# A change to a kernel

A Trainium2 kernel in raw Bass for eight cores. Each change is traced through the code before it is run; then its result is given, and at the end why.

## The inputs

From the reference program:

~~~python
D_MODEL = 1024
BATCH = 8
SEQ = 2048
DEPTH = 4
DEC_BATCH = 128
DEC_SEQ = 1
PAST_LEN = 16384
PAGE_SIZE = 128
CONV_WIDTH = D_MODEL // 2
CONV_HEADS = 8
CONV_K = 3
SSM_WIDTH = D_MODEL // 2
SSM_GROUP = 16
SSM_GROUPS = SSM_WIDTH // SSM_GROUP
SSM_STATE = 64
_FF_RAW = (8 * D_MODEL + 2) // 3
D_FF = ((_FF_RAW + 255) // 256) * 256
N_IN = 3 * CONV_WIDTH + SSM_WIDTH + 2 * D_MODEL
RMS_EPS = 1e-6
DT_MIN = 1e-3
DT_MAX = 1e-1
kernel_name = "gated_conv_s5_hybrid_step"
def setup_inputs(seed: int = 0) -> dict:
    key = jax.random.key(seed)
    ks = jax.random.split(key, 32)
    f32 = jnp.float32
    nrm = lambda k, s, sc: jax.random.normal(k, s, f32) * sc
    lam_im_base = jnp.pi * jnp.arange(SSM_STATE, dtype=f32)
    return {
        "x_prompt": nrm(ks[0], (BATCH, SEQ, D_MODEL), 1.0),
        "x_sample": nrm(ks[1], (DEC_BATCH, DEC_SEQ, D_MODEL), 1.0),
        "state_conv": nrm(ks[2], (DEPTH, DEC_BATCH, CONV_K - 1, CONV_WIDTH), 1.0),
        "state_ssm_re": nrm(ks[3], (DEPTH, DEC_BATCH, SSM_GROUPS, SSM_STATE), 0.5),
        "state_ssm_im": nrm(ks[4], (DEPTH, DEC_BATCH, SSM_GROUPS, SSM_STATE), 0.5),
        "norm1_g": 1.0 + nrm(ks[5], (DEPTH, D_MODEL), 0.02),
        "w_in": nrm(ks[6], (DEPTH, D_MODEL, N_IN), D_MODEL ** -0.5),
        "conv_w": nrm(ks[7], (DEPTH, CONV_K, CONV_WIDTH), CONV_K ** -0.5),
        "conv_b": nrm(ks[8], (DEPTH, CONV_WIDTH), 0.01),
        "ssm_lam_re": -0.5 + nrm(ks[9], (DEPTH, SSM_GROUPS, SSM_STATE), 0.01),
        "ssm_lam_im": lam_im_base + nrm(ks[10], (DEPTH, SSM_GROUPS, SSM_STATE), 0.01),
        "ssm_log_dt": jax.random.uniform(ks[11], (DEPTH, SSM_GROUPS), f32,
                                         math.log(DT_MIN), math.log(DT_MAX)),
        "ssm_b_re": nrm(ks[12], (DEPTH, SSM_GROUPS, SSM_STATE, SSM_GROUP), (2 * SSM_GROUP) ** -0.5),
        "ssm_b_im": nrm(ks[13], (DEPTH, SSM_GROUPS, SSM_STATE, SSM_GROUP), (2 * SSM_GROUP) ** -0.5),
        "ssm_c_re": nrm(ks[14], (DEPTH, SSM_GROUPS, SSM_GROUP, SSM_STATE), SSM_STATE ** -0.5),
        "ssm_c_im": nrm(ks[15], (DEPTH, SSM_GROUPS, SSM_GROUP, SSM_STATE), SSM_STATE ** -0.5),
        "ssm_d": nrm(ks[16], (DEPTH, SSM_WIDTH), 1.0),
        "w_glu": nrm(ks[17], (DEPTH, SSM_WIDTH, SSM_WIDTH), SSM_WIDTH ** -0.5),
        "b_glu": nrm(ks[18], (DEPTH, SSM_WIDTH), 0.01),
        "w_branch": nrm(ks[19], (DEPTH, CONV_WIDTH + SSM_WIDTH, D_MODEL), (D_MODEL // 2) ** -0.5),
        "w_out": nrm(ks[20], (DEPTH, D_MODEL, D_MODEL), (2 * DEPTH * D_MODEL) ** -0.5),
        "norm2_g": 1.0 + nrm(ks[21], (DEPTH, D_MODEL), 0.02),
        "w_gate_up": nrm(ks[22], (DEPTH, D_MODEL, 2 * D_FF), D_MODEL ** -0.5),
        "w_down": nrm(ks[23], (DEPTH, D_FF, D_MODEL), (2 * DEPTH * D_FF) ** -0.5),
        "final_g": 1.0 + nrm(ks[24], (D_MODEL,), 0.02),
    }
~~~

## The kernel

This version passes the check below. Parts that the changes do not touch are left out, as marked.

~~~python
import math
from contextlib import ExitStack
import numpy as np
import concourse.bass as bass
import concourse.mybir as mybir
from concourse.bass_utils import run_bass_kernel_spmd
F32 = mybir.dt.float32
BF16 = mybir.dt.bfloat16
ALU = mybir.AluOpType
AF = mybir.ActivationFunctionType
D = 1024
DEPTH = 4
NS = 16
CW = 512
DFF = 2816
T = 8
NCOL = 1040
EPS = 1e-6
PI = math.pi
SAMPLE_HALF = 1
PTB = {"n1": 0, "n2": 32, "fg": 64, "cw": 72, "cb": 120, "d": 136, "bg": 152}
NPT = 168
FFN_PASSES = ((0, 12), (12, 10))
PRE = {2: 3, 3: 2}
def unit_table(npj=1):
    u = []
    def win(tag, *c):
        u.append((tag, "w_in", 0, 8, list(c)))
# ... lines 29 to 50 left out
UNITS = unit_table()
ULEN = [kt * sum(n for _, n in cols) for (_, _, _, kt, cols) in UNITS]
UOFF = [sum(ULEN[:i]) for i in range(len(ULEN))]
WLEN = sum(ULEN)
class Op:
    __slots__ = ("eng", "fns", "deps", "needed", "val", "sem", "mode", "cost", "prio", "pos", "nbytes", "tab")
TABLE = {"Ln": 1, "Exp": 1, "Gelu": 2, "Sigmoid": 3, "Silu": 4, "Sin": 5}
class Sched:
    ENGS = ("pe", "act", "dve", "pool", "sp")
    def __init__(self):
        self.ops = []
        self.prog = {e: [] for e in self.ENGS}
        self.last_w = {}
        self.readers = {}
        self.last_dma = {}
        self.bias = 0
        self.cur = None
    def group(self):
        self.cur = "open"
    def endgroup(self):
        self.cur = None
    def op(self, eng, fn, reads=(), writes=(), deps=(), dma_sem=None, mode=None, cost=100.0, nbytes=0, tab=0, bias=0):
        d = list(deps)
        for k in reads:
            w = self.last_w.get(k)
            if w is not None:
                d.append(w)
        for k in writes:
            w = self.last_w.get(k)
            if w is not None:
                d.append(w)
            d.extend(self.readers.get(k, ()))
        if dma_sem is not None and dma_sem in self.last_dma:
            d.append(self.last_dma[dma_sem])
        if eng == "pe" and isinstance(self.cur, Op):
            o = self.cur
            assert o.mode == mode
            o.fns.append(fn)
            o.cost += cost
        else:
            o = Op()
            o.eng, o.fns, o.needed, o.val, o.sem = eng, [fn], False, None, dma_sem
            o.mode, o.cost, o.prio, o.nbytes, o.tab = mode, cost, len(self.ops) + self.bias + bias, nbytes, tab
            o.deps = {}
            o.pos = len(self.ops)
            self.ops.append(o)
            if eng == "pe" and self.cur == "open":
                self.cur = o
        for x in d:
            if x is not o:
                o.deps[x.pos] = x
        if dma_sem is not None:
            self.last_dma[dma_sem] = o
        for k in reads:
            self.readers.setdefault(k, []).append(o)
        for k in writes:
            self.last_w[k] = o
            self.readers[k] = []
        return o
    def users(self, keys):
        return [x for k in keys for x in self.readers.get(k, ())]
# ... lines 112 to 208 left out
    def runner(self, e, sems, dsems):
        def body(eng):
            for o in self.prog[e]:
                for x in o.deps:
                    eng.wait_ge(dsems[x.sem] if x.sem is not None else sems[x.eng], x.val)
                for fn in o.fns:
                    ins = fn(eng)
                if o.sem is not None:
                    ins.then_inc(dsems[o.sem], 16)
                elif o.needed:
                    ins.then_inc(sems[e], 1)
        return body
def heapq_push(h, x):
    h.append(x)
    i = len(h) - 1
    while i:
        p = (i - 1) >> 1
        if h[p] <= h[i]:
            break
        h[p], h[i] = h[i], h[p]
        i = p
# ... lines 230 to 246 left out
def build():
    nc = bass.Bass("TRN2", target_bir_lowering=False, dynamic_dma_scratch_size=4096)
    def din(name, shape):
        return nc.dram_tensor(name, list(shape), F32, kind="ExternalInput").ap()
    def dout(name, shape):
        return nc.dram_tensor(name, list(shape), F32, kind="ExternalOutput").ap()
# ... lines 253 to 268 left out
    chd = nc.dram_tensor("chd", [4, 4, 8, 4, 64], F32, kind="Internal").ap()
    es = ExitStack()
    def sb(name, shape, dt=F32):
        return es.enter_context(nc.sbuf_tensor(name, list(shape), dt))
    NSLOT = 6
    X = sb("X", [128, 8, NCOL])
    H = sb("H", [128, 8, NCOL], BF16)
    R = sb("R", [128, 16, NCOL], BF16)
    RING = sb("RING", [128, NSLOT, 2048], BF16)
    NSCR = 10
    SW = 520
    SCR = sb("SCR", [128, NSCR, SW])
    CIN = sb("CIN", [128, 256 + NCOL])
    TW = sb("TW", [128, 2, 16, 128])
    GS = sb("GS", [128, 2, 4, 128])
    HBF = sb("HBF", [128, 2, 2, 4, 129], BF16)
    WBF = sb("WBF", [128, 8, 2, 4, 128], BF16)
    CAF = sb("CAF", [128, 2, 9, 16, 32], BF16)
    KF = sb("KF", [128, 4, 8, 128], BF16)
    BXB = sb("BXB", [128, 2, 16, 32], BF16)
    PRS = sb("PRS", [128, 5, 512])
    AB = sb("AB", [128, 7, 64])
    HC = sb("HC", [128, DEPTH, 2, 16])
    HCR = sb("HCR", [128, 2, 4])
    CONVST = sb("CONVST", [128, DEPTH, 2, 4])
    PT = sb("PT", [128, NPT])
    IDF = sb("IDF", [128, 128])
    ONESB = sb("ONESB", [128, 128], BF16)
    MG2 = sb("MG2", [128, 2])
    EPSC = sb("EPSC", [128, 3])
    SST = sb("SST", [128, 2, 16, NS])
    SSTB = sb("SSTB", [128, 2, 16, NS], BF16)
    SNEW = sb("SNEW", [128, 2, 16, NS])
    SCV = sb("SCV", [128, 2, 4, NS])
    CINS = sb("CINS", [128, 4, NS])
    PS = es.enter_context(nc.psum_tensor("ps", [128, 8, 512], F32))
    NLD = 8
    NST = 8
    sems = {e: es.enter_context(nc.semaphore(f"s_{e}")) for e in Sched.ENGS}
    dsem_names = [f"w{i}" for i in range(NSLOT)] + [f"ld{i}" for i in range(NLD)] + [f"st{i}" for i in range(NST)]
    dsems = {k: es.enter_context(nc.semaphore(f"d_{k}")) for k in dsem_names}
    S = Sched()
    st = {"bank": 0, "nb": 6, "banks": list(range(7)), "scr": 0, "ld": 0, "st": 0}
    def bank():
        lst = st["banks"]
        st["bank"] = (st["bank"] + 1) % len(lst)
        return lst[st["bank"]]
    def scr(n=1):
        i = st["scr"]
        if i + n > NSCR:
            i = 0
        st["scr"] = (i + n) % NSCR
        return i
    def sk(i, n=1):
        return [("scr", i + t) for t in range(n)]
    def pk(*i):
        return [("prs", t) for t in i]
    def groups(c0, n):
        return range(c0 // 128, (c0 + n - 1) // 128 + 1)
    def gk(name, t, c0, n):
        return [(name, t, g) for g in groups(c0, n)]
    def numel(ap):
        m_ = 1
        for x_ in ap.shape[1:]:
            m_ *= x_
        return m_
    def load(out_ap, in_ap, writes, reads=(), deps=()):
        i = st["ld"]
        st["ld"] = (i + 1) % NLD
        return S.op("sp", lambda e: e.dma_start(out=out_ap, in_=in_ap), reads=reads, writes=writes, dma_sem=f"ld{i}",
                    deps=deps, cost=60.0, nbytes=512 * numel(out_ap))
    def store(out_ap, in_ap, reads, writes=()):
        i = st["st"]
        st["st"] = (i + 1) % NST
        return S.op("sp", lambda e: e.dma_start(out=out_ap, in_=in_ap), reads=reads, writes=writes, dma_sem=f"st{i}",
                    cost=60.0, nbytes=512 * numel(in_ap))
    def pmode(lhsT):
        def r_(v):
            return 32 if v <= 32 else (64 if v <= 64 else 128)
        return (r_(lhsT.shape[0]), r_(numel(lhsT)), str(lhsT.dtype))
    def mm(out, lhsT, rhs, start, stop, reads, writes, tag=0, bias=0, **kw):
        n = numel(rhs)
        cost = max(26.0, n * 0.23) if "tile_position" in kw else max(36.0, n / 2.4 + 1.0)
        return S.op("pe", lambda e: e.matmul(out, lhsT=lhsT, rhs=rhs, start=start, stop=stop, **kw),
                    reads=reads, writes=writes, mode=pmode(lhsT) + (tag,), cost=cost, bias=bias)
    def act(out, in_, func, reads, writes, bias_=0, **kw):
        return S.op("act", lambda e: e.activation(out=out, in_=in_, func=func, **kw), reads=reads, writes=writes,
                    cost=180.0 + 0.83 * numel(out), tab=TABLE.get(func.name, 0), bias=bias_)
    def vop(fn, out, reads, writes, bias=0, per=1.04):
        return S.op("dve", fn, reads=reads, writes=writes, cost=155.0 + per * numel(out), bias=bias)
    def tt(out, a, b, op, reads, writes, bias=0):
        return vop(lambda e: e.tensor_tensor(out=out, in0=a, in1=b, op=op), out, reads, writes, bias)
    def ts(out, a, s1, s2, op0, op1, reads, writes):
        return vop(lambda e: e.tensor_scalar(out=out, in0=a, scalar1=s1, scalar2=s2, op0=op0, op1=op1), out, reads, writes)
    def stt(out, a, s, b, op0, op1, reads, writes, bias=0):
        return vop(lambda e: e.scalar_tensor_tensor(out=out, in0=a, scalar=s, in1=b, op0=op0, op1=op1), out, reads, writes,
                   bias, 1.1)
    def cp(out, a, reads, writes):
        return vop(lambda e: e.tensor_copy(out, a), out, reads, writes)
    def bc(ap, dims, off=0):
        return bass.AP(ap.tensor, ap.offset + off, [list(ap.ap[0])] + [list(x) for x in dims])
    def pcol(name, idx):
        r = PTB[name] + idx
        return PT[:, r:r + 1]
    EVICT = -1000000
    LATER = 20000
    def blocks(half):
        if half == SAMPLE_HALF:
            return [(0, 384), (384, 384), (768, 256 + NS)]
        return [(0, 512), (512, 512)]
# ... lines 379 to 381 left out
    def issue_unit(deps=()):
        i = ust["issued"]
        if i >= len(seq):
            return
        _, l, ui = seq[i]
        slot = i % NSLOT
        o, n = UOFF[ui], ULEN[ui]
        S.op("pool", lambda e: e.dma_start(out=RING[:, slot, 0:n], in_=wseq[l, :, o:o + n]),
             writes=[("w", slot)], deps=deps, dma_sem=f"w{slot}", cost=600.0, nbytes=512 * n)
        ust["issued"] = i + 1
    class WU:
        pass
    def next_unit(tag):
        i = ust["next"]
        ui = seq[i][2]
        assert UNITS[ui][0] == tag, (tag, UNITS[ui])
        ust["next"] = i + 1
        w = WU()
        w.n = i
        w.slot = i % NSLOT
        w.kt = UNITS[ui][3]
        w.key = ("w", w.slot)
        w.v = RING[:, w.slot, 0:ULEN[ui]].rearrange("p (k c) -> p k c", k=w.kt)
        return w
    def done_unit(*ws):
        for w in ws:
            over.add(w.n)
        while ust["done"] in over:
            over.discard(ust["done"])
            ust["done"] += 1
            issue_unit()
    def memset(ap, v, writes):
        S.op("pool", lambda e: e.memset(ap, v), writes=writes, cost=100.0 + numel(ap))
    load(AB[:, 4:7, :], lam_in[:, :, :], ["AB"])
# ... lines 416 to 433 left out
        kk = pk(0, 1, 2)
# ... lines 435 to 437 left out
        dt, a, th, e1, x1, x2, c0, s0, c1, s1, den, nr, u1, u2 = (col(z) for z in range(3, 17))
# ... lines 439 to 443 left out
        act(s0, th, AF.Sin, kk, kk, scale=1.0 / 16.0)
# ... lines 445 to 488 left out
    def prep_g(l):
# ... lines 490 to 492 left out
        P = PRS[:, 3, :].rearrange("p (z x) -> p z x", z=2)
        Q = PRS[:, 4, :].rearrange("p (z x) -> p z x", z=2)
# ... lines 495 to 500 left out
        def swap(t):
            return bass.AP(t.tensor, t.offset + 256, [list(t.ap[0]), [-256, 2], [1, 256]])
        def cmul(dst, kd, src, ks, mr, mi, km):
            tt(P, src, mr, ALU.mult, ks + km + ["FFN0"], kP)
            yield
            tt(Q, swap(src), mi, ALU.mult, ks + km, kQ)
            yield
            tt(dst[:, 0, :], P[:, 0, :], Q[:, 0, :], ALU.subtract, kP + kQ, kd)
            yield
            tt(dst[:, 1, :], P[:, 1, :], Q[:, 1, :], ALU.add, kP + kQ, kd)
            yield
# ... lines 512 to 554 left out
        def v4(t):
            return t.rearrange("p z (q c) -> p z q c", q=16)
        def cmul_s(dst, kd, src, ks, zr, zi, conj=False):
            tt(v4(P), v4(src), cmr(zr), ALU.mult, ks + ["AB", "FFN0"], kP)
            yield
            sw = bass.AP(src.tensor, src.offset + 256, [list(src.ap[0]), [-256, 2], [16, 16], [1, 16]])
            tt(v4(Q), sw, cmr(zi), ALU.mult, ks + ["AB"], kQ)
            yield
            tt(dst[:, 0, :], P[:, 0, :], Q[:, 0, :], ALU.add if conj else ALU.subtract, kP + kQ, kd)
            yield
            tt(dst[:, 1, :], P[:, 1, :], Q[:, 1, :], ALU.subtract if conj else ALU.add, kP + kQ, kd)
            yield
        yield from cmul_s(w[cu], kW[cu], stb, kB, 2, 3)
        for g2 in range(2):
            h = slice(64 * g2, 64 * g2 + 64)
            act(BXB[h, :, :, 16 * g2:16 * g2 + 16], v4(w[cu])[h], AF.Copy, kW[cu], ["BXB"])
            yield
        ts(stc[:, 1, :], stc[:, 1, :], -1.0, None, ALU.mult, ALU.bypass, kC + ["FFN0"], kC)
        yield
        src, ks = stc, kC
        for m in range(9):
            for g2 in range(2):
                h = slice(64 * g2, 64 * g2 + 64)
                act(CAF[h, :, m, :, 16 * g2:16 * g2 + 16], v4(src)[h], AF.Copy, ks, ["CAF"])
                yield
            if m < 8:
                cu = 1 - cu
                yield from cmul_s(w[cu], kW[cu], src, ks, 0, 1, conj=True)
                src, ks = w[cu], kW[cu]
        yield "kernels"
        for f in range(4):
            b = 2 + f % 2 if PF["first"] else 7
            S.group()
            for ri in range(2):
                for rg in range(4):
                    q = 4 * f + rg
                    mm(PS[32 * rg:32 * rg + 32, b, 0:256], BXB[:, ri, q, :], CAF[:, ri, 0:8, q, :], ri == 0, ri == 1,
                       ["BXB", "CAF"], [("ps", b)], 0, EVICT, tile_position=(0, 32 * rg))
            S.endgroup()
            yield
            for rg in range(4):
                h = slice(32 * rg, 32 * rg + 32)
                act(KF[h, f, :, 32 * rg:32 * rg + 32], PS[h, b, 0:256].rearrange("p (t c) -> p t c", t=8), AF.Copy,
                    [("ps", b)], [("KF", f)], EVICT)
                yield
            stt(KF[:, f, 0, :], IDF[:], pcol("d", l * 4 + f), KF[:, f, 0, :], ALU.mult, ALU.add, ["IDF", "PT", ("KF", f)], [("KF", f)])
            yield
    def sample_loads(l):
        load(SST[:], sst_in[l], ["SST"])
        load(SCV[:], scv_in[l], ["SCV"])
        act(SSTB[:], SST[:], AF.Copy, ["SST"], ["SSTB"])
        store(sconv_o[l, :, 0], SCV[:, 1], ["SCV"])
    def proj(w, mt, src, name, c0, n, kts=None, b=None):
        if b is None:
            b = bank()
        kts = [(k, k) for k in range(w.kt)] if kts is None else kts
        S.group()
        for i, (kw, ks) in enumerate(kts):
            mm(PS[:, b, 0:n], w.v[:, kw, mt * 128:(mt + 1) * 128], src[:, ks, c0:c0 + n], i == 0, i == len(kts) - 1,
               [w.key] + gk(name, ks, c0, n), [("ps", b)])
        S.endgroup()
        return b
    def proj_by_row(outs, c0, n, bs=None):
        bs = [bank() for _ in outs] if bs is None else bs
        for k in range(8):
            S.group()
            for (w, mt), b in zip(outs, bs):
                mm(PS[:, b, 0:n], w.v[:, k, mt * 128:(mt + 1) * 128], H[:, k, c0:c0 + n], k == 0, k == 7,
                   [w.key] + gk("H", k, c0, n), [("ps", b)])
            S.endgroup()
        return bs
    def norm_block(gname, gidx0, out_h, c0, n, half=None):
        st["nb"] = 13 - st["nb"]
        act(EPSC[:, 2:3], EPSC[:, 0:1], AF.Ln, ["EPSC"] + gk("X", 0, c0, n), ["EPSD"])
        b = st["nb"]
        for kt in range(8):
            act(H[:, kt, c0:c0 + n], X[:, kt, c0:c0 + n], AF.Square, gk("X", kt, c0, n), gk("H", kt, c0, n))
            mm(PS[:, b, 0:n], ONESB[:], H[:, kt, c0:c0 + n], kt == 0, kt == 7, gk("H", kt, c0, n) + ["ONESB"], [("ps", b)], 0, EVICT)
        i = scr()
        act(SCR[:, i, 0:n], PS[:, b, 0:n], AF.Ln, [("ps", b), "EPSC"], sk(i), bias=EPSC[:, 0:1], scale=1.0 / D)
        act(SCR[:, i, 0:n], SCR[:, i, 0:n], AF.Exp, sk(i), sk(i), scale=-0.5)
        for kt in range(8):
            xv = X[:, kt, c0:c0 + n]
            if out_h:
                stt(H[:, kt, c0:c0 + n], xv, pcol(gname, gidx0 + kt), SCR[:, i, 0:n], ALU.mult, ALU.mult,
                    gk("X", kt, c0, n) + ["PT"] + sk(i), gk("H", kt, c0, n))
                continue
            if kt == 0:
                st["scr"] = (i + 1) % NSCR
            o = scr()
            if o == i:
                o = scr()
            stt(SCR[:, o, 0:n], xv, pcol(gname, gidx0 + kt), SCR[:, i, 0:n], ALU.mult, ALU.mult,
                gk("X", kt, c0, n) + ["PT"] + sk(i), sk(o))
            n0 = min(n, 1024 - c0)
            if n0 > 0:
                store(yp[half, :, kt, c0:c0 + n0], SCR[:, o, 0:n0], sk(o))
            if n0 < n:
                store(ysm[:, kt, :], SCR[:, o, max(n0, 0):n], sk(o))
            if half == 0:
                load(X[:, kt, c0:c0 + n], xp[1, :, kt, c0:c0 + n], gk("X", kt, c0, n))
    YA, YS, UT = 0, 4, 8
    MT = [4, 5, 6, 7, 12, 13, 14, 15]
    PF = {"g": None, "first": True}
    def pf_step(n=1):
        g = PF["g"]
        if g is None:
            return
        S.bias = 0 if PF["first"] else LATER
        for _ in range(n):
            try:
                if next(g) == "kernels" and PF["first"]:
                    return True
            except StopIteration:
                PF["g"] = None
                break
        S.bias = 0
    def pf_finish():
        while PF["g"] is not None:
            if pf_step(64):
                break
    SEQ_LH = [(h_, l_) for h_ in range(2) for l_ in range(DEPTH)]
    def add_x(j, c0, n, b):
        tt(X[:, j, c0:c0 + n], X[:, j, c0:c0 + n], PS[:, b, 0:n], ALU.add, gk("X", j, c0, n) + [("ps", b)], gk("X", j, c0, n), EVICT)
    def mixer(half, l):
        blks = blocks(half)
        has_s = half == SAMPLE_HALF
        st["banks"] = [4, 5, 6, 7]
        w0_, w1_ = next_unit("zu"), next_unit("zu")
        for bi, (c0, n) in enumerate(blks):
            bs = proj_by_row([(w0_, 0), (w0_, 1), (w1_, 0), (w1_, 1)], c0, n, [4 * (bi % 2) + z for z in range(4)])
            for f, b in enumerate(bs):
                act(R[:, UT + f, c0:c0 + n], PS[:, b, 0:n], AF.Copy, [("ps", b)], gk("R", UT + f, c0, n))
        done_unit(w0_, w1_)
        def stage_b(f):
            for hf in range(2):
                S.group()
                for s in range(T):
                    m = T - 1 - s
                    for ri in range(2):
                        for rg in (hf, hf + 2):
                            h = slice(32 * rg, 32 * rg + 32)
                            c = 256 * (rg % 2) + 128 * ri
                            mm(PS[:, rg // 2, c:c + 128], WBF[h, m, ri, f, :], R[h, UT + f, s * 128:(s + 1) * 128],
                               hf == 0 and s == 0 and ri == 0, s == T - 1, ["WBF", ("R", UT + f, s)], [("ps", rg // 2)],
                               tag=hf, tile_position=(32 * rg, 0), skip_group_check=True)
                S.endgroup()
        def scan(f):
            hb = f % 2
            gsk, hbk, hck = ["GS"], [("HBF", hb)], [("HC", l, f)]
            qs = slice(4 * f, 4 * f + 4)
            v1 = PRS[:, 0:2, :].rearrange("p r (q k) -> p r q k", q=4)
            v2 = PRS[:, 2:4, :].rearrange("p r (q k) -> p r q k", q=4)
            k1, k2 = pk(0, 1), pk(2, 3)
            p0 = PS[:, 0, 0:1]
            psg = bass.AP(p0.tensor, p0.offset, [list(p0.ap[0]), [128, 2], [256, 4], [1, 128]])
            psx = bass.AP(p0.tensor, p0.offset + 128, [list(p0.ap[0]), [-128, 2], [256, 4], [1, 128]])
            pb = [("ps", 0), ("ps", 1)]
            Cb = bc(TW[:, 0, qs, :], [[0, 2], [128, 4], [1, 128]])
            Sb = bc(TW[:, 1, qs, :], [[0, 2], [128, 4], [1, 128]])
            g = GS
            tt(v1, psg, Cb, ALU.mult, pb + ["TW"], k1)
            tt(v2, psx, Sb, ALU.mult, pb + ["TW"], k2)
            tt(g[:, 0], v1[:, 0], v2[:, 0], ALU.add, k1 + k2, [("GS", 0)])
            tt(g[:, 1], v1[:, 1], v2[:, 1], ALU.subtract, k1 + k2, [("GS", 1)])
            rt = R[:, 12 + hb, 0:1024].bitcast(F32)
            rt4 = rt.rearrange("p (q k) -> p q k", q=4)
            kr = gk("R", 12 + hb, 0, NCOL)
            r8 = AB[:, 6, 16 * l + 4 * f:16 * l + 4 * f + 4]
            act(rt4[:, :, 1:128], bc(r8, [[1, 4], [0, 127]]), AF.Copy, ["AB"], kr)
            act(rt4[:, :, 0:1], bc(r8, [[1, 4], [1, 1]]), AF.Copy, ["AB"], kr, scale=0.0)
            if half:
                act(HBF[:, hb, :, :, 0:1], HC[:, l, :, qs].rearrange("p r (q o) -> p r q o", o=1), AF.Copy, hck, hbk)
                tt(HCR[:, :, :], HC[:, l, :, qs], bc(r8, [[0, 2], [1, 4]]), ALU.mult, hck + ["AB"], ["HCR"])
                g1 = g[:, :, :, 0]
                tt(g1, g1, HCR[:, :, :], ALU.add, ["HCR", ("GS", 0), ("GS", 1)], [("GS", 0), ("GS", 1)])
            for ri in range(2):
                vop(lambda e, ri=ri: e.tensor_tensor_scan(
                    out=g[:, ri].rearrange("p q k -> p (q k)"), data0=rt, data1=g[:, ri].rearrange("p q k -> p (q k)"),
                    initial=HC[:, l, ri, 4 * f:4 * f + 1], op0=ALU.mult, op1=ALU.add),
                    g[:, ri], [("GS", ri)] + kr + hck, [("GS", ri, q) for q in range(4)], 0, 2.3)
            gk_ = [("GS", ri) for ri in range(2)] + [("GS", ri, q) for ri in range(2) for q in range(4)]
            g0 = GS[:, 0, 0, 0:1]
            gx = bass.AP(g0.tensor, g0.offset + 512, [list(g0.ap[0]), [-512, 2], [128, 4], [1, 128]])
            tt(v1, g[:, :, :, :], Cb, ALU.mult, gk_ + ["TW"], k1)
            tt(v2, gx, Sb, ALU.mult, gk_ + ["TW"], k2 + gk_)
            tt(HBF[:, hb, 0, :, 1:129], v1[:, 0], v2[:, 0], ALU.subtract, k1 + k2, hbk)
            tt(HBF[:, hb, 1, :, 1:129], v1[:, 1], v2[:, 1], ALU.add, k1 + k2, hbk)
            o1 = lambda t: t[:, :, 127]
            tt(HC[:, l, 0, qs], o1(v1[:, 0]), o1(v2[:, 0]), ALU.subtract, k1 + k2, hck)
            tt(HC[:, l, 1, qs], o1(v1[:, 1]), o1(v2[:, 1]), ALU.add, k1 + k2, hck)
        def conv_proj(w, f):
            for bi, (c0, n) in enumerate(blks):
                early = f == 0 and bi == 0 and len(blks) == 2
                bv = proj(w, 1, H, "H", c0, n, b=3 if early else None)
                bc_ = proj(w, 0, H, "H", c0, n, b=2 if early else None)
                iv = scr()
                act(SCR[:, iv, 0:n], PS[:, bv, 0:n], AF.Copy, [("ps", bv)], sk(iv))
                tt(CIN[:, 256 + c0:256 + c0 + n], PS[:, bc_, 0:n], SCR[:, iv, 0:n], ALU.mult, [("ps", bc_)] + sk(iv), ["CIN"], EVICT)
        def conv_rest(wb_, f):
            w0, w1, w2, cb = pcol("cw", l * 12 + f), pcol("cw", l * 12 + 4 + f), pcol("cw", l * 12 + 8 + f), pcol("cb", l * 4 + f)
            ia = scr(2)
            acc = bass.AP(SCR[:].tensor, SCR[:, ia, :].offset, [list(SCR[:].ap[0]), [1, NCOL]])
            ka = sk(ia, 2)
            ncol = 1040 if has_s else 1024
            row = lambda a: CIN[:, 128 * a:128 * a + 256].rearrange("p (r k) -> p r k", r=2)
            kc = [("CONVST", l, f)]
            act(acc[:, 0:ncol], CIN[:, 256:256 + ncol], AF.Identity, ["CIN", "PT"], ka, scale=w2, bias=cb)
            act(row(0)[:, :, 1:128], row(8)[:, :, 0:127], AF.Copy, ["CIN"], ["CINW"])
            if half:
                act(row(0)[:, :, 0:1], CONVST[:, l, :, f:f + 1], AF.Copy, kc, ["CINW"])
            act(CONVST[:, l, :, f:f + 1], row(8)[:, :, 127:128], AF.Copy, ["CIN"], kc)
            rd = ["CIN", "CINW", "PT"] + ka
            stt(acc[:, 0:1024], CIN[:, 128:1152], w1, acc[:, 0:1024], ALU.mult, ALU.add, rd, ka)
            stt(acc[:, 0:1024], CIN[:, 0:1024], w0, acc[:, 0:1024], ALU.mult, ALU.add, rd, ka)
            if has_s:
                sa = acc[:, 1024:1040]
                act(CINS[:, f, :], CIN[:, 1280:1296], AF.Copy, ["CIN"], ["CINS"])
                stt(sa, SCV[:, 1, f, :], w1, sa, ALU.mult, ALU.add, ["SCV", "PT"] + ka, ka)
                stt(sa, SCV[:, 0, f, :], w0, sa, ALU.mult, ALU.add, ["SCV", "PT"] + ka, ka)
            for (c0, n) in blks:
                b = proj(wb_, f % 2, H, "H", c0, n)
                tt(R[:, YA + f, c0:c0 + n], acc[:, c0:c0 + n], PS[:, b, 0:n], ALU.mult, ka + [("ps", b)], gk("R", YA + f, c0, n), EVICT)
        def stage_a(f):
            for bi in range(2):
                S.group()
                for tau in range(T):
                    j0 = max(4 * bi, tau)
                    if j0 > 4 * bi + 3:
                        continue
                    nn = (4 * bi + 4 - j0) * 128
                    mm(PS[:, 2 + bi, (j0 - 4 * bi) * 128:512], KF[:, f, tau, :], R[:, UT + f, (j0 - tau) * 128:(j0 - tau) * 128 + nn],
                       tau == 0, False, [("KF", f)] + gk("R", UT + f, (j0 - tau) * 128, nn), [("ps", 2 + bi)], skip_group_check=True)
                S.endgroup()
        def stage_d(f):
            hb = f % 2
            for bi in range(2):
                S.group()
                for j in range(4):
                    for ri in range(2):
                        for rg in range(4):
                            mm(PS[32 * rg:32 * rg + 32, 2 + bi, j * 128:(j + 1) * 128], CAF[:, ri, 4 * bi + j + 1, 4 * f + rg, :], HBF[:, hb, ri, rg, 0:128],
                               False, j == 3 and ri == 1, ["CAF", ("HBF", hb)], [("ps", 2 + bi)], tile_position=(0, 32 * rg), skip_group_check=True)
                S.endgroup()
            for bi in range(2):
                act(R[:, YS + f, 512 * bi:512 * bi + 512], PS[:, 2 + bi, :], AF.Gelu, [("ps", 2 + bi)], gk("R", YS + f, 512 * bi, 512))
        def sample_ssm():
            ar = bc(AB[:, 0, 16 * l:16 * l + 16], [[1, 16], [0, NS]])
            ai = bc(AB[:, 1, 16 * l:16 * l + 16], [[1, 16], [0, NS]])
            i = scr()
            t1 = SCR[:, i, 0:256].rearrange("p (q t) -> p q t", t=NS)
            t2 = SCR[:, i, 256:512].rearrange("p (q t) -> p q t", t=NS)
            kk = sk(i)
            for ri in range(2):
                tt(t1, SST[:, ri], ar, ALU.mult, ["SST", "AB"], kk)
                tt(t2, SST[:, 1 - ri], ai, ALU.mult, ["SST", "AB"], kk)
                tt(SNEW[:, ri], t1, t2, ALU.subtract if ri == 0 else ALU.add, kk, ["SNEW"])
            for hf in range(2):
                S.group()
                for f in range(4):
                    for ri in range(2):
                        for rg in (hf, hf + 2):
                            h = slice(32 * rg, 32 * rg + 32)
                            c = (rg % 2) * 128 + f * 32 + ri * NS
                            mm(PS[:, rg // 2, c:c + NS], WBF[h, 0, ri, f, :], R[h, UT + f, 1024:1024 + NS],
                               hf == 0 and f == 0 and ri == 0, True, ["WBF", ("R", UT + f, 8)], [("ps", rg // 2)],
                               tag=hf, tile_position=(32 * rg, 0), skip_group_check=True)
                S.endgroup()
            for ri in range(2):
                for bk in range(2):
                    dst = SNEW[:, ri].rearrange("p (f b h) t -> p b h f t", f=4, b=2)[:, bk]
                    src = PS[:, bk, 0:256].rearrange("p (h f r t) -> p r h f t", h=2, f=4, r=2)[:, ri]
                    tt(dst, dst, src, ALU.add, [("ps", bk), "SNEW"], ["SNEW"])
            b = 2
            S.group()
            for f in range(4):
                mm(PS[:, b, NS * f:NS * f + NS], KF[:, f, 0, :], R[:, UT + f, 1024:1024 + NS], f == 0, False,
                   [("KF", f), ("R", UT + f, 8)], [("ps", b)], skip_group_check=True)
            S.endgroup()
            S.group()
            for f in range(4):
                for ri in range(2):
                    for rg in range(4):
                        mm(PS[32 * rg:32 * rg + 32, b, NS * f:NS * f + NS], CAF[:, ri, 1, 4 * f + rg, :], SSTB[:, ri, 4 * f + rg, :],
                           False, ri == 1, ["CAF", "SSTB"], [("ps", b)], tile_position=(0, 32 * rg), skip_group_check=True)
            S.endgroup()
            act(R[:, YS:YS + 4, 1024:1024 + NS], PS[:, b, 0:4 * NS].rearrange("p (f t) -> p f t", f=4), AF.Gelu, [("ps", b)],
                [("R", YS + f, 8) for f in range(4)])
            store(sconv_o[l, :, 1], CINS[:], ["CINS"])
            store(ssn_o[l], SNEW[:], ["SNEW"])
        wbz = None
        for f in range(4):
# ... lines 847 to 849 left out
                wbz = next_unit("zb")
            conv_proj(wc, f)
            done_unit(wc)
            if PF["first"]:
                pf_finish()
                PF["first"] = False
            stage_a(f)
            scan(f)
            stage_d(f)
            conv_rest(wbz, f)
            if f % 2:
                done_unit(wbz)
        if has_s:
            sample_ssm()
        def slot():
            i = scr()
            return SCR[:, i, :], sk(i)
        def gate(w, c0, n, slots=None):
            bga = proj(w, 0, H, "H", c0, n)
            bgs = proj(w, 1, H, "H", c0, n)
            sa, sb_ = (slot(), slot()) if slots is None else slots
            act(sa[0][:, 0:n], PS[:, bga, 0:n], AF.Sigmoid, [("ps", bga)], sa[1])
            act(sb_[0][:, 0:n], PS[:, bgs, 0:n], AF.Sigmoid, [("ps", bgs)], sb_[1])
            return sa, sb_
        def merge(w, j, sa, sb_, c0, n):
            boa = proj(w, j % 2, R, "R", c0, n, kts=[(k, YA + k) for k in range(4)])
            bob = proj(w, j % 2, R, "R", c0, n, kts=[(4 + k, UT + k) for k in range(4)])
            (va, ka), (vb, kb) = (sa[0][:, 0:n], sa[1]), (sb_[0][:, 0:n], sb_[1])
            tt(va, va, PS[:, boa, 0:n], ALU.mult, ka + [("ps", boa)], ka)
            tt(vb, vb, PS[:, bob, 0:n], ALU.mult, kb + [("ps", bob)], kb)
            tt(R[:, MT[j], c0:c0 + n], va, vb, ALU.add, ka + kb, gk("R", MT[j], c0, n))
        npj = PRE[len(blks)]
        free = [(SCR[:, i, :], sk(i)) for i in range(8)] + [(R[:, z, :].bitcast(F32), gk("R", z, 0, NCOL)) for z in (14, 15)]
        pre = {}
# ... lines 884 to 897 left out
        for (c0, n) in blks:
# ... lines 899 to 913 left out
        for j in range(8):
# ... lines 915 to 926 left out
            if j % 2:
                done_unit(wbr)
    def wout_and_norm(half, l):
        blks = blocks(half)
        st["banks"] = list(range(6))
        ws = [next_unit("wo") for _ in range(2)]
        def out(w, jh, c0, n):
            for mt in range(2):
                b = proj(w, mt, R, "R", c0, n, kts=[(k, MT[k]) for k in range(8)])
                add_x(2 * jh + mt, c0, n, b)
        for (c0, n) in blks:
            for jh in range(2):
                out(ws[jh], jh, c0, n)
        done_unit(*ws)
        ws = [next_unit("wo") for _ in range(2)]
        for (c0, n) in blks:
            for jh in range(2):
                out(ws[jh], 2 + jh, c0, n)
            norm_block("n2", l * 8, True, c0, n)
        done_unit(*ws)
    def ffn(half, l, tail):
        blks = blocks(half)
        st["banks"] = list(range(7))
        def glu_out(bg, bu, ti, c0, n):
            i = scr()
            act(SCR[:, i, 0:n], PS[:, bg, 0:n], AF.Silu, [("ps", bg)], sk(i))
            tt(R[:, ti, c0:c0 + n], SCR[:, i, 0:n], PS[:, bu, 0:n], ALU.mult, sk(i) + [("ps", bu)],
               gk("R", ti, c0, n) + (["FFN0"] if t0 == 0 and ti == 1 else []))
        for pi, (t0, nt) in enumerate(FFN_PASSES):
            k0 = 0
            if pi == 0:
                wa, wb_ = next_unit("fgu"), next_unit("fgu")
                for bi, (c0, n) in enumerate(blks):
                    bs = proj_by_row([(wa, 0), (wa, 1), (wb_, 0), (wb_, 1)], c0, n, [4 * (bi % 2) + z for z in range(4)])
                    glu_out(bs[0], bs[1], 0, c0, n)
                    glu_out(bs[2], bs[3], 1, c0, n)
                done_unit(wa, wb_)
                k0 = 2
            for ti in range(k0, nt):
                w = next_unit("fgu")
                for (c0, n) in blks:
                    bg = proj(w, 0, H, "H", c0, n)
                    bu = proj(w, 1, H, "H", c0, n)
                    glu_out(bg, bu, ti, c0, n)
                    pf_step(PFN)
                done_unit(w)
            js = range(8) if pi == 0 else range(4)
            for j in js:
                w = next_unit("fd")
                for (c0, n) in blks:
                    b = proj(w, 0, R, "R", c0, n)
                    add_x(j, c0, n, b)
                    pf_step(PFN)
                done_unit(w)
            if pi == 1:
                pf_finish()
                st["banks"] = list(range(6))
                ws = [next_unit("fd") for _ in range(4)]
                for (c0, n) in blks:
                    for j in range(4, 8):
                        b = proj(ws[j - 4], 0, R, "R", c0, n)
                        add_x(j, c0, n, b)
                    tail(c0, n)
                done_unit(*ws)
    PFN = 4
    xl = []
    for bi, (c0, n) in enumerate(blocks(0)):
        for kh in range(4):
            xl.append(load(X[:, 2 * kh:2 * kh + 2, c0:c0 + n], xp[0, :, 2 * kh:2 * kh + 2, c0:c0 + n],
                           [k for kt in (2 * kh, 2 * kh + 1) for k in gk("X", kt, c0, n)], deps=xl[kh:kh + 1] if bi else ()))
        if bi == 0:
            issue_unit(xl[1:2])
            issue_unit(xl[2:3])
    for i in range(2, NSLOT):
        issue_unit(xl[4 + min(i - 2, 3):5 + min(i - 2, 3)])
    params()
    PF["g"] = prep_g(0)
    for (c0, n) in blocks(0):
        norm_block("n1", 0, True, c0, n)
    pf_finish()
    for idx, (half, l) in enumerate(SEQ_LH):
        if half == SAMPLE_HALF:
            sample_loads(l)
        mixer(half, l)
        st["banks"] = list(range(7))
        wout_and_norm(half, l)
        if idx + 1 < len(SEQ_LH):
            PF["g"] = prep_g(SEQ_LH[idx + 1][1])
        def tail(c0, n):
            if l + 1 < DEPTH:
                norm_block("n1", (l + 1) * 8, True, c0, n)
                return
            norm_block("fg", 0, False, c0, n, half)
            if half == 0:
                if c0 == 0:
                    norm_block("n1", 0, True, *blocks(1)[0])
        ffn(half, l, tail)
        if half == 0 and l + 1 == DEPTH:
            load(X[:, :, 1024:1040], xs[:, :, :], [("X", kt, 8) for kt in range(8)])
            for (c0, n) in blocks(1)[1:]:
                norm_block("n1", 0, True, c0, n)
    store(hc_o[:, :, :, :], HC[:], [("HC", l_, f) for l_ in range(DEPTH) for f in range(4)])
    store(pconv_o[:, :, :, :], CONVST[:], [("CONVST", l_, f) for l_ in range(DEPTH) for f in range(4)])
# ... lines 1030 to 1041 left out
_NC = None
def kernel(**inp):
    global _NC
    if _NC is None:
        _NC = build()
    nc = _NC
    def f(a):
        return np.ascontiguousarray(np.asarray(a, dtype=np.float32))
# ... lines 1050 to 1056 left out
    def rows(a, per):
        return f(a).reshape(-1, 128).T[:, :per]
# ... lines 1059 to 1098 left out
~~~

## The check

Each version is built for the chip and then run in the instruction-level simulator with its race detector on. The run must end, and the outputs must be finite and agree with the reference within bounds. A version can fail by a data race, a semaphore race, a deadlock, NaN or inf, wrong values, a read of memory that it has not written, or a refusal by the build. The simulator fills memory that was never written with NaN and refuses most reads of bytes that still belong to an earlier tile.

## Change 1, to the kernel above

~~~diff
--- before.py
+++ after.py
@@ -289,7 +289,8 @@
     PRS = sb("PRS", [128, 5, 512])
     AB = sb("AB", [128, 7, 64])
     HC = sb("HC", [128, DEPTH, 2, 16])
-    HCR = sb("HCR", [128, 2, 4])
+    HCR = sb("HCR", [128, 2, 16])
+    SCVW = sb("SCVW", [128, 4, NS])
     CONVST = sb("CONVST", [128, DEPTH, 2, 4])
     PT = sb("PT", [128, NPT])
     IDF = sb("IDF", [128, 128])
@@ -348,7 +349,7 @@
         return (r_(lhsT.shape[0]), r_(numel(lhsT)), str(lhsT.dtype))
     def mm(out, lhsT, rhs, start, stop, reads, writes, tag=0, bias=0, **kw):
         n = numel(rhs)
-        cost = max(26.0, n * 0.23) if "tile_position" in kw else max(36.0, n / 2.4 + 1.0)
+        cost = max(7.0, n * 0.108) if "tile_position" in kw else max(36.0, n / 2.4 + 1.0)
         return S.op("pe", lambda e: e.matmul(out, lhsT=lhsT, rhs=rhs, start=start, stop=stop, **kw),
                     reads=reads, writes=writes, mode=pmode(lhsT) + (tag,), cost=cost, bias=bias)
     def act(out, in_, func, reads, writes, bias_=0, **kw):
@@ -604,6 +605,22 @@
         load(SCV[:], scv_in[l], ["SCV"])
         act(SSTB[:], SST[:], AF.Copy, ["SST"], ["SSTB"])
         store(sconv_o[l, :, 0], SCV[:, 1], ["SCV"])
+        ar = bc(AB[:, 0, 16 * l:16 * l + 16], [[1, 16], [0, NS]])
+        ai = bc(AB[:, 1, 16 * l:16 * l + 16], [[1, 16], [0, NS]])
+        i = scr()
+        t1 = SCR[:, i, 0:256].rearrange("p (q t) -> p q t", t=NS)
+        t2 = SCR[:, i, 256:512].rearrange("p (q t) -> p q t", t=NS)
+        kk = sk(i)
+        for ri in range(2):
+            tt(t1, SST[:, ri], ar, ALU.mult, ["SST", "AB"], kk)
+            tt(t2, SST[:, 1 - ri], ai, ALU.mult, ["SST", "AB"], kk)
+            tt(SNEW[:, ri], t1, t2, ALU.subtract if ri == 0 else ALU.add, kk, ["SNEW"])
+        w = [bc(pcol("cw", l * 12 + 4 * z), [[1, 4], [0, NS]]) for z in range(2)]
+        tt(SCVW[:], SCV[:, 1], w[1], ALU.mult, ["SCV", "PT"], ["SCVW"])
+        t3 = SCR[:, i, 0:64].rearrange("p (q t) -> p q t", t=NS)
+        tt(t3, SCV[:, 0], w[0], ALU.mult, ["SCV", "PT"], kk)
+        tt(SCVW[:], SCVW[:], t3, ALU.add, kk + ["SCVW"], ["SCVW"])
+        tt(HCR[:], HC[:, l], bc(AB[:, 6, 16 * l:16 * l + 16], [[0, 2], [1, 16]]), ALU.mult, [("HC", l, f) for f in range(4)] + ["AB"], ["HCR"])
     def proj(w, mt, src, name, c0, n, kts=None, b=None):
         if b is None:
             b = bank()
@@ -687,18 +704,16 @@
                 act(R[:, UT + f, c0:c0 + n], PS[:, b, 0:n], AF.Copy, [("ps", b)], gk("R", UT + f, c0, n))
         done_unit(w0_, w1_)
         def stage_b(f):
-            for hf in range(2):
-                S.group()
-                for s in range(T):
-                    m = T - 1 - s
-                    for ri in range(2):
-                        for rg in (hf, hf + 2):
-                            h = slice(32 * rg, 32 * rg + 32)
-                            c = 256 * (rg % 2) + 128 * ri
-                            mm(PS[:, rg // 2, c:c + 128], WBF[h, m, ri, f, :], R[h, UT + f, s * 128:(s + 1) * 128],
-                               hf == 0 and s == 0 and ri == 0, s == T - 1, ["WBF", ("R", UT + f, s)], [("ps", rg // 2)],
-                               tag=hf, tile_position=(32 * rg, 0), skip_group_check=True)
-                S.endgroup()
+            S.group()
+            for s in range(T):
+                m = T - 1 - s
+                for ri in range(2):
+                    for rg in range(4):
+                        h = slice(32 * rg, 32 * rg + 32)
+                        mm(PS[:, rg, 128 * ri:128 * ri + 128], WBF[h, m, ri, f, :], R[h, UT + f, s * 128:(s + 1) * 128],
+                           s == 0 and ri == 0, s == T - 1, ["WBF", ("R", UT + f, s)], [("ps", rg)],
+                           tile_position=(32 * rg, 0), skip_group_check=True)
+            S.endgroup()
         def scan(f):
             hb = f % 2
             gsk, hbk, hck = ["GS"], [("HBF", hb)], [("HC", l, f)]
@@ -707,9 +722,9 @@
             v2 = PRS[:, 2:4, :].rearrange("p r (q k) -> p r q k", q=4)
             k1, k2 = pk(0, 1), pk(2, 3)
             p0 = PS[:, 0, 0:1]
-            psg = bass.AP(p0.tensor, p0.offset, [list(p0.ap[0]), [128, 2], [256, 4], [1, 128]])
-            psx = bass.AP(p0.tensor, p0.offset + 128, [list(p0.ap[0]), [-128, 2], [256, 4], [1, 128]])
-            pb = [("ps", 0), ("ps", 1)]
+            psg = bass.AP(p0.tensor, p0.offset, [list(p0.ap[0]), [128, 2], [512, 4], [1, 128]])
+            psx = bass.AP(p0.tensor, p0.offset + 128, [list(p0.ap[0]), [-128, 2], [512, 4], [1, 128]])
+            pb = [("ps", z) for z in range(4)]
             Cb = bc(TW[:, 0, qs, :], [[0, 2], [128, 4], [1, 128]])
             Sb = bc(TW[:, 1, qs, :], [[0, 2], [128, 4], [1, 128]])
             g = GS
@@ -725,9 +740,8 @@
             act(rt4[:, :, 0:1], bc(r8, [[1, 4], [1, 1]]), AF.Copy, ["AB"], kr, scale=0.0)
             if half:
                 act(HBF[:, hb, :, :, 0:1], HC[:, l, :, qs].rearrange("p r (q o) -> p r q o", o=1), AF.Copy, hck, hbk)
-                tt(HCR[:, :, :], HC[:, l, :, qs], bc(r8, [[0, 2], [1, 4]]), ALU.mult, hck + ["AB"], ["HCR"])
                 g1 = g[:, :, :, 0]
-                tt(g1, g1, HCR[:, :, :], ALU.add, ["HCR", ("GS", 0), ("GS", 1)], [("GS", 0), ("GS", 1)])
+                tt(g1, g1, HCR[:, :, qs], ALU.add, ["HCR", ("GS", 0), ("GS", 1)], [("GS", 0), ("GS", 1)])
             for ri in range(2):
                 vop(lambda e, ri=ri: e.tensor_tensor_scan(
                     out=g[:, ri].rearrange("p q k -> p (q k)"), data0=rt, data1=g[:, ri].rearrange("p q k -> p (q k)"),
@@ -745,9 +759,8 @@
             tt(HC[:, l, 1, qs], o1(v1[:, 1]), o1(v2[:, 1]), ALU.add, k1 + k2, hck)
         def conv_proj(w, f):
             for bi, (c0, n) in enumerate(blks):
-                early = f == 0 and bi == 0 and len(blks) == 2
-                bv = proj(w, 1, H, "H", c0, n, b=3 if early else None)
-                bc_ = proj(w, 0, H, "H", c0, n, b=2 if early else None)
+                bv = proj(w, 1, H, "H", c0, n)
+                bc_ = proj(w, 0, H, "H", c0, n)
                 iv = scr()
                 act(SCR[:, iv, 0:n], PS[:, bv, 0:n], AF.Copy, [("ps", bv)], sk(iv))
                 tt(CIN[:, 256 + c0:256 + c0 + n], PS[:, bc_, 0:n], SCR[:, iv, 0:n], ALU.mult, [("ps", bc_)] + sk(iv), ["CIN"], EVICT)
@@ -770,62 +783,50 @@
             if has_s:
                 sa = acc[:, 1024:1040]
                 act(CINS[:, f, :], CIN[:, 1280:1296], AF.Copy, ["CIN"], ["CINS"])
-                stt(sa, SCV[:, 1, f, :], w1, sa, ALU.mult, ALU.add, ["SCV", "PT"] + ka, ka)
-                stt(sa, SCV[:, 0, f, :], w0, sa, ALU.mult, ALU.add, ["SCV", "PT"] + ka, ka)
+                tt(sa, sa, SCVW[:, f, :], ALU.add, ["SCVW"] + ka, ka)
             for (c0, n) in blks:
                 b = proj(wb_, f % 2, H, "H", c0, n)
                 tt(R[:, YA + f, c0:c0 + n], acc[:, c0:c0 + n], PS[:, b, 0:n], ALU.mult, ka + [("ps", b)], gk("R", YA + f, c0, n), EVICT)
-        def stage_a(f):
-            for bi in range(2):
+        def stage_y(f):
+            hb = f % 2
+            for b in range(4):
                 S.group()
                 for tau in range(T):
-                    j0 = max(4 * bi, tau)
-                    if j0 > 4 * bi + 3:
+                    j0 = max(2 * b, tau)
+                    if j0 > 2 * b + 1:
                         continue
-                    nn = (4 * bi + 4 - j0) * 128
-                    mm(PS[:, 2 + bi, (j0 - 4 * bi) * 128:512], KF[:, f, tau, :], R[:, UT + f, (j0 - tau) * 128:(j0 - tau) * 128 + nn],
-                       tau == 0, False, [("KF", f)] + gk("R", UT + f, (j0 - tau) * 128, nn), [("ps", 2 + bi)], skip_group_check=True)
+                    nn = (2 * b + 2 - j0) * 128
+                    mm(PS[:, b, 256 + (j0 - 2 * b) * 128:512], KF[:, f, tau, :], R[:, UT + f, (j0 - tau) * 128:(j0 - tau) * 128 + nn],
+                       tau == 0, False, [("KF", f)] + gk("R", UT + f, (j0 - tau) * 128, nn), [("ps", b)], skip_group_check=True)
                 S.endgroup()
-        def stage_d(f):
-            hb = f % 2
-            for bi in range(2):
+            for b in range(4):
                 S.group()
-                for j in range(4):
+                for j in range(2):
                     for ri in range(2):
                         for rg in range(4):
-                            mm(PS[32 * rg:32 * rg + 32, 2 + bi, j * 128:(j + 1) * 128], CAF[:, ri, 4 * bi + j + 1, 4 * f + rg, :], HBF[:, hb, ri, rg, 0:128],
-                               False, j == 3 and ri == 1, ["CAF", ("HBF", hb)], [("ps", 2 + bi)], tile_position=(0, 32 * rg), skip_group_check=True)
+                            mm(PS[32 * rg:32 * rg + 32, b, 256 + j * 128:384 + j * 128], CAF[:, ri, 2 * b + j + 1, 4 * f + rg, :], HBF[:, hb, ri, rg, 0:128],
+                               False, j == 1 and ri == 1, ["CAF", ("HBF", hb)], [("ps", b)], tile_position=(0, 32 * rg), skip_group_check=True)
                 S.endgroup()
             for bi in range(2):
-                act(R[:, YS + f, 512 * bi:512 * bi + 512], PS[:, 2 + bi, :], AF.Gelu, [("ps", 2 + bi)], gk("R", YS + f, 512 * bi, 512))
+                act(R[:, YS + f, 512 * bi:512 * bi + 512].rearrange("p (b c) -> p b c", b=2), PS[:, 2 * bi:2 * bi + 2, 256:512], AF.Gelu,
+                    [("ps", 2 * bi), ("ps", 2 * bi + 1)], gk("R", YS + f, 512 * bi, 512))
         def sample_ssm():
-            ar = bc(AB[:, 0, 16 * l:16 * l + 16], [[1, 16], [0, NS]])
-            ai = bc(AB[:, 1, 16 * l:16 * l + 16], [[1, 16], [0, NS]])
-            i = scr()
-            t1 = SCR[:, i, 0:256].rearrange("p (q t) -> p q t", t=NS)
-            t2 = SCR[:, i, 256:512].rearrange("p (q t) -> p q t", t=NS)
-            kk = sk(i)
+            S.group()
+            for f in range(4):
+                for ri in range(2):
+                    for rg in range(4):
+                        h = slice(32 * rg, 32 * rg + 32)
+                        c = f * 32 + ri * NS
+                        mm(PS[:, rg, c:c + NS], WBF[h, 0, ri, f, :], R[h, UT + f, 1024:1024 + NS],
+                           f == 0 and ri == 0, True, ["WBF", ("R", UT + f, 8)], [("ps", rg)],
+                           tile_position=(32 * rg, 0), skip_group_check=True)
+            S.endgroup()
+            pb = [("ps", z) for z in range(4)]
             for ri in range(2):
-                tt(t1, SST[:, ri], ar, ALU.mult, ["SST", "AB"], kk)
-                tt(t2, SST[:, 1 - ri], ai, ALU.mult, ["SST", "AB"], kk)
-                tt(SNEW[:, ri], t1, t2, ALU.subtract if ri == 0 else ALU.add, kk, ["SNEW"])
-            for hf in range(2):
-                S.group()
-                for f in range(4):
-                    for ri in range(2):
-                        for rg in (hf, hf + 2):
-                            h = slice(32 * rg, 32 * rg + 32)
-                            c = (rg % 2) * 128 + f * 32 + ri * NS
-                            mm(PS[:, rg // 2, c:c + NS], WBF[h, 0, ri, f, :], R[h, UT + f, 1024:1024 + NS],
-                               hf == 0 and f == 0 and ri == 0, True, ["WBF", ("R", UT + f, 8)], [("ps", rg // 2)],
-                               tag=hf, tile_position=(32 * rg, 0), skip_group_check=True)
-                S.endgroup()
-            for ri in range(2):
-                for bk in range(2):
-                    dst = SNEW[:, ri].rearrange("p (f b h) t -> p b h f t", f=4, b=2)[:, bk]
-                    src = PS[:, bk, 0:256].rearrange("p (h f r t) -> p r h f t", h=2, f=4, r=2)[:, ri]
-                    tt(dst, dst, src, ALU.add, [("ps", bk), "SNEW"], ["SNEW"])
-            b = 2
+                dst = SNEW[:, ri].rearrange("p (f r) t -> p r f t", f=4)
+                src = PS[:, 0:4, 0:128].rearrange("p g (f r t) -> p r g f t", f=4, r=2)[:, ri]
+                tt(dst, dst, src, ALU.add, pb + ["SNEW"], ["SNEW"])
+            b = bank()
             S.group()
             for f in range(4):
                 mm(PS[:, b, NS * f:NS * f + NS], KF[:, f, 0, :], R[:, UT + f, 1024:1024 + NS], f == 0, False,
@@ -853,12 +854,13 @@
             if PF["first"]:
                 pf_finish()
                 PF["first"] = False
-            stage_a(f)
             scan(f)
-            stage_d(f)
+            if f:
+                stage_y(f - 1)
             conv_rest(wbz, f)
             if f % 2:
                 done_unit(wbz)
+        stage_y(3)
         if has_s:
             sample_ssm()
         def slot():
@@ -970,6 +972,11 @@
                     glu_out(bg, bu, ti, c0, n)
                     pf_step(PFN)
                 done_unit(w)
+            nh, nl = (half, l + 1) if l + 1 < DEPTH else (half + 1, 0)
+            if pi == 0 and nh == SAMPLE_HALF:
+                S.bias = LATER
+                sample_loads(nl)
+                S.bias = 0
             js = range(8) if pi == 0 else range(4)
             for j in js:
                 w = next_unit("fd")
@@ -1005,8 +1012,6 @@
         norm_block("n1", 0, True, c0, n)
     pf_finish()
     for idx, (half, l) in enumerate(SEQ_LH):
-        if half == SAMPLE_HALF:
-            sample_loads(l)
         mixer(half, l)
         st["banks"] = list(range(7))
         wout_and_norm(half, l)
~~~

### Trace

1. Diff inventory, in order.
- HCR grows from [128,2,4] to [128,2,16]; SCVW [128,4,16] is new.
- The tiled-matmul cost estimate changes.
- `sample_loads` now also computes the SNEW base, SCVW and HCR for all 16 q.
- `stage_b`: one group, row tile rg writes bank rg, columns 0:256 (before: banks 0 and 1 in two tagged groups).
- `scan`: psg/psx use stride 512, `pb` covers banks 0..3, HCR is indexed by `qs`.
- `conv_proj`: the forced banks 3 and 2 are gone.
- `conv_rest`: one add of SCVW replaces two stt.
- `stage_a` and `stage_d` become `stage_y`, banks 0..3, columns 256:512; the Gelu reads two banks.
- `sample_ssm`: row tile rg to bank rg; the output bank comes from `bank()`.
- Loop: scan(f), then stage_y(f-1); stage_y(3) after the loop.
- `sample_loads` moves from the main loop into `ffn`, pass 0.

2. SBUF space. Bytes per partition before: X 33280, H 16640, R 33280, RING 24576, SCR 20800, CIN 5184, TW 16384, GS 4096, HBF 4128, WBF 16384, CAF 18432, KF 8192, BXB 2048, PRS 10240, AB 1792, HC 512, HCR 32, CONVST 128, PT 672, IDF 512, ONESB 256, MG2 8, EPSC 12, SST 2048, SSTB 1024, SNEW 2048, SCV 512, CINS 256. That makes 223476. The change adds 96 + 256, giving 223828. With 229376 active and the kernel's `dynamic_dma_scratch_size=4096`, about 225,100 remain. It fits by about 1,200 bytes.

3. Cost. It only feeds the list scheduler; dependencies come from keys in `S.op`. Part of the scheduler is left out; the printed `op` records the edges.

4. `sample_loads`. bc(pcol("cw", l*12+4z), [[1,4],[0,16]]) reads PT columns l*12+4z+f, the same as w0 (z=0) and w1 (z=1) in `conv_rest`. SCVW is written under "SCVW" before its read. t3 shares scratch i with t1/t2 under the same key. All DVE operands are in SBUF, fp32. Closed.

5. When does it run? At (0,3), nh=1 and nl=0; at (1,0), (1,1), (1,2), nl is 1, 2, 3; at (1,3), nh=2, so it does not run. Four calls, one for each sample-half mixer. Is HC final there? HC[:, nl] was last written by half 0's mixer at layer nl, already emitted. scan(f) alters only its own `qs`, so HCR taken beforehand holds the same values. SNEW's overwrite waits on the previous `store(ssn_o[l], ...)` by its reader key. SST, SCV and SSTB are handled the same way, and `S.bias` returns to 0.

6. `stage_b` accumulation. Bank rg gets start at s=0, ri=0, which clears the bits of the whole bank. The ri=1 write at s=0 finds clear bits and overwrites; s=1..7 add. The Trainium skill says different row tiles may not write one bank at once; here each row tile owns a bank. All lhsT are [32,128] bf16 with tag 0, so `assert o.mode == mode` holds.

7. `scan` addresses. psg = ri*128 + rg*512 + k, where bank rg begins at 512*rg. psx starts at 128 and steps -128. Both match the new `stage_b` layout.

8. `stage_y` extents. b=0: tau 0 writes 256:512; tau 1 has j0=1, nn=128, writes 384:512 from UT columns 0:128. b=1: tau 0..2 write 256:512 from the start (j0=2), tau 3 writes 384:512. b=3: tau 0..6 have j0=6, tau 7 has j0=7. The CAF index 2b+j+1 runs 1..8, as before. Does the start at tau=0 destroy stage_b(f) data in columns 0:256? It clears bits only, and that group is already complete; moreover the write waits for scan(f)'s reads through ("ps", b). stage_b(f+1) waits for the Gelu reads likewise.

9. HBF. stage_y(f-1) reads slot (f-1)%2, scan(f) writes slot f%2, and scan(f+1) is held by the ("HBF", hb) readers. stage_y(3) reads slot 1 after the loop. Sound.

10. `sample_ssm`. Column f*32+ri*16 in bank rg; src view p g f t against dst q = 4f+r, with r=rg. Both are 4x4x16. The output bank is one of 4..7, tracked by key. No overlap.

11. `conv_proj` uses banks 4..7 with keys. The early use of 3 and 2 is gone, which frees banks 2 and 3 at f=0. Who else uses banks 2 and 3? In `prep_g`: `b = 2 + f % 2 if PF["first"] else 7`, writing `PS[32 * rg:32 * rg + 32, b, 0:256]`. No hunk touches this.

12. When does that code run with PF["first"] True? `prep_g(0)` is set up before the first mixer, and the startup `pf_finish()` stops at `yield "kernels"`, because `pf_step` returns True. The rest runs from the mixer at f=0: `if PF["first"]: pf_finish()`. PF["first"] becomes False only afterwards, so the four kernel groups take banks 2, 3, 2, 3.

13. Where is stage_b(0) emitted relative to this? The call is in the left-out lines 847-849. They stand right after `for f in range(4):` and before the nested `wbz = next_unit("zb")`, thus ahead of `conv_proj` and `pf_finish()`. Nothing printed after `pf_finish()` calls `stage_b`, and the diff changes nothing there. So the emission order is stage_b(0), conv_proj, prep_g kernels, scan(0).

14. Follow the bytes. stage_b(0) leaves row tiles 2 and 3 in banks 2 and 3, columns 0:256. The kernel matmuls at f=0 and f=2 (bank 2) and f=1 and f=3 (bank 3) start with `ri == 0`, on all four 32-partition strips, over exactly columns 0:256. Does a key stop them? They write ("ps",2) and ("ps",3); the last writer is stage_b(0) with no reader yet, so the edge only places them after it. The EVICT bias cannot reverse that edge. scan(0) then reads ("ps",2) and ("ps",3), whose last writers are the kernel groups of f=2 and f=3. Before the change scan read banks 0 and 1 only, untouched by `prep_g`.

15. Effect. In psg and psx, q=2 and q=3 of f=0 carry B/C kernel products instead of chunk inputs, at half 0, layer 0. These are written, finite and ordered by dependencies, so they give neither a race nor an unwritten read. GS, HBF and HC for these q are wrong, stage_y(0) adds them to the output, and the later layers inherit the error. Four of 32 SSM groups are affected across the first 1024 prompt columns, on every core.

16. Weighing. Space, operand rules, bank ownership and hoisted reads close. The overwrite of banks 2 and 3 before scan(0) holds on every schedule, since the keys enforce it. The forecast is a run that ends with finite but wrong outputs. What remains uncertain is the tolerance and the exact text of lines 847-849.

Verdict before the run: it gives wrong values (chance of passing: 5 in 100).

### Result

The version failed with a data race.

~~~text
PsumBankConflict: PSUM bank conflict (core 0): DVE READ(ps) and the earlier Activation READ(ps) both use PSUM bank 2, partitions 0-31, and nothing orders them: the earlier instruction is Activation instruction #114 and engine DVE is only synchronized with Activation instructions through #113.
Prior Instruction I-28072 : ACT Activation out=[dt.bfloat16@KF_set+2048:[[4096, 32], [128, 8], [1, 32]]] in=[dt.float32@ps_set+1024:[[4096, 32], [1, 256]], 0, 1, 0] func=ActivationFunctionType.Copy  update:S[s_act]++1
Current Instruction I-33234 : DVE TensorTensor out=[dt.float32@PRS_set:[[2560, 128], [1, 1024]]] in=[dt.float32@ps_set:[[4096, 128], [128, 2], [512, 4], [1, 128]], dt.float32@TW_set:[[4096, 128], [0, 2], [1, 512]]] op=AluOpType.mult 
~~~

## Trying a fix

Step 14 found the overwrite. The Activation read at ps+1024 into KF+2048 is the f=2 copy, rg=0, of bank 2; the DVE multiply into PRS is scan(0)'s psg read, ordered behind writers, not other readers. Prep kernels need keyed banks that stage_b leaves alone: 4 and 5.

~~~diff
--- before.py
+++ after.py
@@ -585,5 +585,5 @@
         yield "kernels"
         for f in range(4):
-            b = 2 + f % 2 if PF["first"] else 7
+            b = 4 + f % 2 if PF["first"] else 7
             S.group()
             for ri in range(2):
~~~

With banks 4 and 5 the kernel products no longer touch stage_b(0)'s sums, and scan(0)'s PSUM reads depend on stage_b alone. The conv projections share those banks, but their keys put each write after the earlier reads and carry the edge to the next projection. No space is added. The remaining risk is a fault elsewhere in the change that the first stop hid, such as in the hoisted sample work or stage_y. Chance of passing: 87 in 100.

The patched version passed the check.

The run confirms that first-pass kernels in banks 4 and 5 remove the reported conflict, and the outputs agree with the reference; the patched version was not run on a chip. The move ends both the overwrite and the shared read, and keeps all of change 1. It gives up some freedom: those kernel matmuls now wait for conv_proj(0)'s reads of the two banks, and the next projections there wait for the `KF` copies.

## Why change 1 failed

`S.op` gives a read only the `last_w` edge; `self.readers` is consulted for writes alone. Two engines that read one bank after the same write are thus unordered unless another edge happens to order them, and the message shows that none did here. Before the change `scan` read banks 0 and 1 only, so the kernels' banks 2 and 3 were harmless. By the Trainium skill's PSUM page, overlapping ScalarE and VectorE reads in one bank and quadrant raise `PSUM_COLLISION` and mostly return wrong data; the overwrite would harm a chip regardless. That `stage_b(0)` comes before the kernels is inferred from the printed lines around the left-out lines 847-849; the shared read is in the message itself.

The trace in hindsight. Steps 11 to 14 found the right line and the banks it shares with `scan`. Step 15 went wrong: "ordered by dependencies, so they give neither a race". It checked write against read and never read against read, though the copy's `[("ps", b)]` and scan's `pb` are both plain reads of one bank on two engines. The race could be seen before the run.

Step 16 then ranked only wrong values, which are compared after a checker has already stopped at the bank conflict. No run carried those values to an output.

Step 15 is also too narrow about the damage: `HC` is carried into half 1 through `if half:`, so the error would not end with the first 1024 columns. The space total of 223828 bytes recounts correctly.

Step 8 names the wrong neighbours, without harm. In the order of step 13, with `stage_y(f - 1)` called after `scan(f)`, the last stage_b group before stage_y(f) in its banks is stage_b(f+1), read by scan(f+1), and for f=3 stage_b(3), with stage_y(2) in between. Within one mixer the stage_b that waits for stage_y(f)'s Gelu reads is then stage_b(f+2), for f=0 and f=1, not stage_b(f+1). The keys order these accesses all the same.

To carry over. When a change widens the PSUM banks an engine reads, list every other reader and writer of those banks. If two engines read one bank and quadrant after the same write, dependency tracking that gives a read only an edge to the last writer does not order them. Unless some other edge does, that is a bank conflict.
